# A change to a kernel

A Trainium2 kernel in Tile. Each change is traced through the code before it is run; then its result is given, and at the end why.

## The reference

~~~python
import math
import jax, jax.numpy as jnp
from jax import lax
import numpy as np
D_MODEL = 2048
BATCH = 1
SEQ = 1024
DEPTH = 1
D_MIX = D_MODEL
SB_HEADS = 8
SB_HEAD_DIM = 128
SB_WIDTH = SB_HEADS * SB_HEAD_DIM
DF_HEADS = 8
DF_QK_DIM = 64
DF_V_DIM = 2 * DF_QK_DIM
DF_WIDTH = DF_HEADS * DF_V_DIM
ROPE_DIM = DF_QK_DIM // 4
ROPE_THETA = 500000.0
PLE_DIM = 256
Q_BLOCK = 128
NORM_EPS = 1e-6
SUBLN_EPS = 1e-5
LAMBDA_STD = 0.1
IN_SIZES = (SB_WIDTH, SB_WIDTH, SB_WIDTH, SB_WIDTH,
            DF_HEADS * 2 * DF_QK_DIM, DF_HEADS * 2 * DF_QK_DIM,
            DF_WIDTH, DF_WIDTH)
IN_COLS = sum(IN_SIZES)
kernel_name = "hybrid_stickbreak_diffattn_ple"
def rmsnorm(x, g, eps=NORM_EPS):
    xf = x.astype(jnp.float32)
    y = xf * lax.rsqrt(jnp.mean(xf * xf, axis=-1, keepdims=True) + eps)
    return (y * g.astype(jnp.float32)).astype(x.dtype)
def partial_rope(x, pos):
    half = ROPE_DIM // 2
    inv_freq = ROPE_THETA ** (-jnp.arange(0, ROPE_DIM, 2, dtype=jnp.float32) / ROPE_DIM)
    ang = pos.astype(jnp.float32)[:, None] * inv_freq[None, :]
    cos = jnp.cos(ang)[:, None, None, :].astype(x.dtype)
    sin = jnp.sin(ang)[:, None, None, :].astype(x.dtype)
    x1 = x[..., :half]
    x2 = x[..., half:ROPE_DIM]
    rot = jnp.concatenate([x1 * cos - x2 * sin, x2 * cos + x1 * sin], axis=-1)
    return jnp.concatenate([rot, x[..., ROPE_DIM:]], axis=-1)
def stick_breaking_attention(q, k, v):
    B, S, H, Dh = q.shape
    nb = S // Q_BLOCK
    scale = Dh ** -0.5
    kpos = jnp.arange(S)
    qb = q.reshape(B, nb, Q_BLOCK, H, Dh).transpose(1, 0, 2, 3, 4)
    def block(args):
        qi, bi = args
        z = jnp.einsum('bqhd,bkhd->bhqk', qi, k).astype(jnp.float32) * scale
        qpos = bi * Q_BLOCK + jnp.arange(Q_BLOCK)
        mask = kpos[None, :] < qpos[:, None]
        log_not_beta = jnp.where(mask, -jax.nn.softplus(z), 0.0)
        later = lax.cumsum(log_not_beta, axis=3, reverse=True) - log_not_beta
        w = jnp.where(mask, jnp.exp(jax.nn.log_sigmoid(z) + later), 0.0)
        return jnp.einsum('bhqk,bkhd->bqhd', w.astype(v.dtype), v)
    out = lax.map(block, (qb, jnp.arange(nb)))
    return out.transpose(1, 0, 2, 3, 4).reshape(B, S, H, Dh)
def differential_attention(q, k, v, lam):
    B, S, H, _, dq = q.shape
    nb = S // Q_BLOCK
    scale = dq ** -0.5
    kpos = jnp.arange(S)
    qb = q.reshape(B, nb, Q_BLOCK, H, 2, dq).transpose(1, 0, 2, 3, 4, 5)
    def block(args):
        qi, bi = args
        s = jnp.einsum('bqhcd,bkhcd->bhcqk', qi, k).astype(jnp.float32) * scale
        qpos = bi * Q_BLOCK + jnp.arange(Q_BLOCK)
        mask = kpos[None, :] <= qpos[:, None]
        pr = jax.nn.softmax(jnp.where(mask, s, -jnp.inf), axis=-1)
        a = pr[:, :, 0] - lam * pr[:, :, 1]
        return jnp.einsum('bhqk,bkhd->bqhd', a.astype(v.dtype), v)
    out = lax.map(block, (qb, jnp.arange(nb)))
    return out.transpose(1, 0, 2, 3, 4).reshape(B, S, H, v.shape[-1])
def setup_inputs(seed: int = 0) -> dict:
    key = jax.random.key(seed)
    ks = jax.random.split(key, 16)
    f32 = jnp.float32
    nrm = lambda k, shape, scale: jax.random.normal(k, shape, f32) * scale
    return {
        "x": nrm(ks[0], (BATCH, SEQ, D_MODEL), 1.0),
        "p": nrm(ks[1], (DEPTH, BATCH, SEQ, PLE_DIM), 1.0),
        "norm_mix_g": 1.0 + nrm(ks[2], (DEPTH, D_MODEL), 0.02),
        "w_in": nrm(ks[3], (DEPTH, D_MODEL, IN_COLS), D_MODEL ** -0.5),
        "lambda_q1": nrm(ks[4], (DEPTH, DF_QK_DIM), LAMBDA_STD),
        "lambda_k1": nrm(ks[5], (DEPTH, DF_QK_DIM), LAMBDA_STD),
        "lambda_q2": nrm(ks[6], (DEPTH, DF_QK_DIM), LAMBDA_STD),
        "lambda_k2": nrm(ks[7], (DEPTH, DF_QK_DIM), LAMBDA_STD),
        "subln_g": 1.0 + nrm(ks[8], (DEPTH, DF_V_DIM), 0.02),
        "w_out": nrm(ks[9], (DEPTH, D_MIX, D_MODEL), D_MIX ** -0.5),
        "norm_ple_g": 1.0 + nrm(ks[10], (DEPTH, D_MODEL), 0.02),
        "w_ple_gate": nrm(ks[11], (DEPTH, D_MODEL, D_MODEL), D_MODEL ** -0.5),
        "w_ple_proj": nrm(ks[12], (DEPTH, PLE_DIM, D_MODEL), PLE_DIM ** -0.5),
        "norm_final_g": 1.0 + nrm(ks[13], (D_MODEL,), 0.02),
    }
def reference(x, p, norm_mix_g, w_in, lambda_q1, lambda_k1, lambda_q2, lambda_k2, subln_g,
              w_out, norm_ple_g, w_ple_gate, w_ple_proj, norm_final_g):
    B, S, _ = x.shape
    pos = jnp.arange(S)
    split_at = [int(v) for v in np.cumsum(IN_SIZES)[:-1]]
    h = x
    for i in range(DEPTH):
        lambda_init = 0.8 - 0.6 * math.exp(-0.3 * i)
        hn = rmsnorm(h, norm_mix_g[i])
        proj = hn @ w_in[i]
        sb_q, sb_k, sb_v, sb_g, df_q, df_k, df_v, df_g = jnp.split(proj, split_at, axis=-1)
        sb_shape = (B, S, SB_HEADS, SB_HEAD_DIM)
        sb_out = stick_breaking_attention(sb_q.reshape(sb_shape), sb_k.reshape(sb_shape),
                                          sb_v.reshape(sb_shape)).reshape(B, S, SB_WIDTH)
        qk_shape = (B, S, DF_HEADS, 2, DF_QK_DIM)
        dq = partial_rope(df_q.reshape(qk_shape), pos)
        dk = partial_rope(df_k.reshape(qk_shape), pos)
        lam = (jnp.exp(jnp.sum(lambda_q1[i] * lambda_k1[i]).astype(jnp.float32))
               - jnp.exp(jnp.sum(lambda_q2[i] * lambda_k2[i]).astype(jnp.float32))
               + lambda_init)
        df_out = differential_attention(dq, dk, df_v.reshape(B, S, DF_HEADS, DF_V_DIM), lam)
        df_out = rmsnorm(df_out, subln_g[i], SUBLN_EPS) * (1.0 - lambda_init)
        df_out = df_out.reshape(B, S, DF_WIDTH)
        mixed = jnp.concatenate([sb_out * jax.nn.silu(sb_g), df_out * jax.nn.silu(df_g)], axis=-1)
        h = h + mixed @ w_out[i]
        gate = jax.nn.sigmoid(rmsnorm(h, norm_ple_g[i]) @ w_ple_gate[i])
        h = h + gate * (p[i] @ w_ple_proj[i])
    return rmsnorm(h, norm_final_g)
_drawn_inputs = setup_inputs
def setup_inputs(seed=0):
    import zlib
    import numpy as np
    out = dict(_drawn_inputs(seed))
    spreads = {}
    factors = {'norm_mix_g': 3.93,
     'lambda_k1': 6.312,
     'lambda_q2': 6.707,
     'subln_g': 69.371,
     'norm_ple_g': 200.0,
     'norm_final_g': 21.283,
     'p': 3.172,
     'w_ple_gate': 4.517,
     'w_ple_proj': 3.175}
    for name, (base, spread) in spreads.items():
        noise = np.random.default_rng([zlib.crc32(name.encode()), seed]).standard_normal(out[name].shape)
        drawn = base * np.exp(spread * noise) if base else spread * noise
        out[name] = __import__('jax').numpy.asarray(drawn.astype(out[name].dtype))
    for name, factor in factors.items():
        out[name] = (out[name] * factor).astype(out[name].dtype)
    return out
~~~

## The kernel

This version passes the check below. Parts that the changes do not touch are left out, as marked.

~~~python
import math
from collections import deque
from contextlib import ExitStack
from functools import partial
import numpy as np
import concourse.bass as bass
import concourse.tile as tile
from concourse import mybir
from concourse import bacc as _bacc
from concourse.bass_utils import run_bass_kernel_spmd
F32 = mybir.dt.float32
F32R = mybir.dt.float32r
# ... lines 13 to 16 left out
P = 128
D = 2048
S = 1024
HALF = 512
NK = D // P
H = 8
SB_SCALE = 128.0 ** -0.5
DF_SCALE = 64.0 ** -0.5
ORDER = [hd for j in range(8) for hd in (H + j, j)]
NVG = 2 * H
EARLY = ORDER[-2:]
KT = [2 * pc + k2 + 8 * kh for pc in range(4) for k2 in range(2) for kh in range(2)]
EPS = 1e-6
SUB_EPS = 1e-5
PRIO = 300
GVT = 1, 2, 3, 4, 5, 6, 7, 8, 14, 15, 16, 17
GLAT = {'S4': 4, 'S1': 4, 'S2': 4}
# ... lines 34 to 53 stand in the diff
}
LAM0 = 0.8 - 0.6 * math.exp(0.0)
NEG = -1.0e30
def build(nc, tc, ap):
    with ExitStack() as ctx:
        _body(ctx, nc, tc, ap)
def _body(ctx, nc, tc, ap):
    PSUM = bass.MemoryType.PSUM
    const = ctx.enter_context(tc.tile_pool(name="const", bufs=1))
    xp = ctx.enter_context(tc.tile_pool(name="xp", bufs=1))
    wp = ctx.enter_context(tc.tile_pool(name="wp", bufs=2))
    ev = ctx.enter_context(tc.tile_pool(name="ev", bufs=1))
    pp = ctx.enter_context(tc.tile_pool(name="pp", bufs=2, space=PSUM))
    dram = ctx.enter_context(tc.tile_pool(name="dram", bufs=1, space=bass.MemoryType.DRAM))
    V, G, A, T = nc.vector, nc.gpsimd, nc.scalar, nc.tensor
    gvec = const.tile([P, 3, NK], F32, name="gvec", tag="gvec")
# ... lines 70 to 75 left out
    ones = onesr.bitcast(F32)
    G.memset(ones, 1.0 / P)
    eps6 = const.tile([P, 1], F32, name="eps6", tag="eps6")
    G.memset(eps6, EPS)
    eps5 = const.tile([P, 1], F32, name="eps5", tag="eps5")
    G.memset(eps5, SUB_EPS)
# ... lines 82 to 93 left out
        V.tensor_scalar(lam, lam, LAM0, None, op0=ALU.add)
    lastadd, lastx, lastw, lastsig = [None], [None], [None], [None]
    def rstd_from(ms, scale, eps_t, eps, out, t):
        A.activation(out, ms, AF.Ln, bias=eps_t[:, 0:1], scale=scale)
        A.activation(out, out, AF.Exp, scale=-0.5)
        V.scalar_tensor_tensor(t, ms, eps / scale, out, op0=ALU.add, op1=ALU.mult)
        V.scalar_tensor_tensor(t, t, -0.5 * scale, out, op0=ALU.mult, op1=ALU.mult)
        V.scalar_tensor_tensor(out, t, 1.5, out, op0=ALU.add, op1=ALU.mult)
    class SumSq:
        def __init__(self, pool, tag, bufs=1, sq=("sq", 2)):
            self.sq = sq
            self.acc = pool.tile([P, HALF], F32, name="ssq", tag=tag, bufs=bufs)
            self.first = True
            self.tail = []
        def add(self, t, eng=G):
            if self.first:
                A.activation(self.acc, t, AF.Square)
                self.first = False
            else:
                s = ev.tile([P, HALF], F32, name="sq", tag=self.sq[0], bufs=self.sq[1])
                A.activation(s, t, AF.Square)
                lastadd[0] = eng.tensor_tensor(self.acc, self.acc, s, op=ALU.add)
# ... lines 116 to 120 left out
        def rstd(self, pool, tag):
            ps = pp.tile([P, HALF], F32, name="ssps", tag="t")
            n = len(self.tail)
            T.matmul(ps, ones, self.acc, start=True, stop=n == 0)
            for i, s in enumerate(self.tail):
                T.matmul(ps, ones, s, start=False, stop=i == n - 1)
            out = pool.tile([P, HALF], F32, name="rstd", tag=tag, bufs=1)
            rstd_from(ps, 1.0 / NK, eps6, EPS, out, self.acc)
            return out
    def split_scaled(kt, src, gcol, place=None):
# ... lines 131 to 136 left out
        else:
            lastx[0] = A.activation(h, src, AF.Copy, scale=gcol)
# ... lines 139 to 208 left out
    def unit(X, acc=None, mid=None):
        if acc is None:
            acc = [pp.tile([P, HALF], F32, name=f"acc{c}", tag="acc", bufs=2) for c in range(2)]
        for pc in range(4):
# ... lines 213 to 215 left out
            for c in range(2):
                for j in range(4):
                    k2, kh = j // 2, j % 2
                    xh, xl = X[pc * 2 + k2 + 8 * kh]
                    first = pc == 0 and j == 0
                    last = pc == 3 and j == 3
                    T.matmul(acc[c], hi[:, k2, kh, c, :], xh, start=first, stop=False)
# ... lines 223 to 226 left out
    mixed_d = dram.tile([2, NK, P, HALF], F32, name="mixed_d", tag="mixed_d")
# ... lines 228 to 231 left out
    h_d = dram.tile([2, NK, P, HALF], F32, name="h_d", tag="h_d")
    part_d = dram.tile([8, P, HALF], F32, name="part_d", tag="part_d")
    half_d = dram.tile([2, NK, P, HALF], F32, name="half_d", tag="half_d")
# ... lines 235 to 238 left out
    def mixed(half, hd, t):
        ph, second, i = hd % H // 4, hd < H, hd % 4
        S1, S2, S3, S4 = [comb_d[ph, j, i] for j in range(4)]
        if half == 1 or second:
            nc.sync.dma_start(mixed_d[half, hd], t)
        if half == 1:
            n = ev.tile([P, HALF], F32, name="neg", tag="xt", bufs=4)
            A.activation(n, t, AF.Copy, scale=-1.0)
            if second:
                G.dma_start(S4, n, accum_op=ALU.add)
            else:
                for d in (S2, S3, S4):
                    nc.sync.dma_start(d, n)
            return
        if second:
            G.dma_start(S1, t, accum_op=ALU.add)
        else:
            nc.sync.dma_start(S1, t)
            G.dma_start(S3, t, accum_op=ALU.add)
        G.dma_start(S2, t, accum_op=ALU.add)
        G.dma_start(S4, t, accum_op=ALU.add)
    def attention(at, pz, half, hd, q, qz, K, KL, VV, sg, vg, rcol):
# ... lines 261 to 271 left out
        sqs = {}
        def scores(c, rb):
# ... lines 274 to 293 left out
            def masked():
                mask = masks
                if rb == 3:
                    zm = ev.tile([P, P], F32, name="zm", tag="zm", bufs=1)
                    V.tensor_tensor(zm, z[:, 2 * P:3 * P], mask, op=ALU.add)
                    mask = zm
                V.tensor_tensor(z[:, rs], z[:, rs], mask, op=ALU.add)
            side.later(TICK["sb_stick"][0], masked)
            return z
        def weights(rb, c):
# ... lines 304 to 306 left out
            if sb:
                def one():
                    pt = at.tile([P, S], F32, name="pt", tag="pt")
                    bt = row_block("bt", rb)
                    A.activation(pt[:, off + 1:nkey], z[:, off:nkey - 1], AF.Sigmoid, scale=rcol[:, 0, rb:rb + 1])
                    A.activation(bt[:, vw], z[:, vw], AF.Sigmoid, scale=rcol[:, 1, rb:rb + 1])
# ... lines 313 to 321 left out
                for dt, fn in zip(TICK["sb_stick"][1:], (one, two, three)):
                    side.later(dt, fn)
                return
            def top():
# ... lines 326 to 331 left out
                side.later(TICK["df_soft"][1], partial(one, mx))
            def one(mx):
# ... lines 334 to 337 left out
                A.activation(et[:, vw], z[:, vw], AF.Exp, bias=mx[:, 0:1], scale=-1.0, accum_out=l[:, c:c + 1])
                es[rb, c] = et, l[:, c:c + 1]
            def two():
# ... lines 341 to 343 left out
                A.activation(et[:, vw], et[:, vw], AF.Copy, scale=l[:, 0:1])
# ... lines 345 to 349 left out
            side.later(TICK["df_soft"][0], top)
            if c:
                side.later(TICK["df_soft"][2], two)
                side.later(TICK["df_soft"][3], three)
        def values():
            if sb:
                vps = pz.tile([P, 8, P], F32, name="vps", tag="z")[:, 0:4, :]
            else:
                vps = pp.tile([P, 4, P], F32, name="vps", tag="t")
# ... lines 359 to 362 left out
            def low():
                V.tensor_tensor(v[:, 1], vps, v[:, 0].bitcast(F32), op=ALU.subtract)
                if half == 1:
                    G.dma_start(v_d[hd], v.rearrange("p a b c -> p (a b c)"))
            side.later(TICK["vparts"][1], low)
            VV.insert(0, v)
        def turn(pr, g):
            g0 = 2 * (pr + g)
            tp = pp.tile([P, 2, 2 * P], F32, name="tp", tag="t")
# ... lines 372 to 399 left out
        def mix(pr, g):
            if g == 0:
                avs[pr] = pp.tile([P, 4, P], F32, name="av", tag="t")
# ... lines 403 to 436 left out
            def squared():
# ... lines 438 to 443 left out
                sqs[0] = both, sq, sqh
            def low():
                both, sq, sqh = sqs[0]
                sql = ev.tile([P, HALF], F32R, name="sql", tag="xt", bufs=4)
                V.tensor_tensor(sql, sq, sqh.bitcast(F32), op=ALU.subtract)
                sqs[0] = both, sq, sqh, sql
            side.later(TICK["squared"][0], squared)
            side.later(TICK["squared"][1], low)
        def norm():
            rs_, t, sqh, sql = sqs[0]
            msq = pp.tile([P, HALF], F32, name="msq", tag="t")
            T.matmul(msq, onesr, sqh, start=True, stop=False)
            T.matmul(msq, onesr, sql, start=False, stop=True)
            def roots():
                A.activation(rs_, msq, AF.Ln, bias=eps5[:, 0:1], scale=1.0)
                A.activation(rs_, rs_, AF.Exp, scale=-0.5)
# ... lines 460 to 473 left out
        if sb:
            t0 = tick("turn") + 2 * tick("lag") - 64
            ss, t1, tv = [[t0 - tick("lag") + t] for t in tick("sb_scores")], t0 + tick("sb_turn")[half] - 15, tick("sb_v")
        else:
            t0 = tick("turn") - 32
            ss = [[t0 + t for t in tick("df_scores")[2 * rb:2 * rb + 2]] for rb in range(4)]
            t1, tv = t0 + tick("df_turn")[half], t0 + tick("df_v")
# ... lines 481 to 488 left out
        if not sb:
            steps.append((t0 - 21.5, partial(A.preload_act_table_set, LOGS)))
            steps.append((t0 + 12, partial(A.preload_act_table_set, SIGS)))
            if half == 0 and hd == ORDER[-2]:
                steps.append((t0 + tick("df_norm") - 2.1, partial(A.preload_act_table_set, LOGS)))
            steps.append((t0 + tick("df_norm"), norm))
        return steps
    with tc.tile_pool(name="at", bufs=2) as at, tc.tile_pool(name="pz", bufs=2, space=PSUM) as pz:
# ... lines 497 to 500 left out
        PLACE = {
            "A11": [("x", kt) for kt in KT[0:4]],
            "A12": [("x", kt) for kt in KT[4:8]],
            "S2": [("x", kt) for kt in KT[8:12]],
            "S4": [("x", kt) for kt in KT[12:16]],
            "S1": [("at", t) for t in ("q", "k", "k2", "v2")],
            "S3": [("at", t) for t in ("v", "pt", "pt", "q")],
            "A22": [("at", t) for t in ("k", "k2", "v2", "v")],
# ... lines 509 to 513 left out
        class Seven:
# ... lines 515 to 531 left out
            def split(self, nm, i, hi, lo, gain=None, raw=None, apart=False):
# ... lines 533 to 535 left out
                else:
                    A.activation(hi, raw, AF.Copy, scale=gain)
# ... lines 538 to 547 left out
            def product(self, u, ph, nm, o, start, tick=False):
                wh, wl = self.wq.pop((u, ph, nm))
                for k in range(4):
                    xh, xl = self.XC[nm, k]
                    w = slice(k * P, k * P + P)
                    T.matmul(o, wh[:, w], xh, start=start and k == 0, stop=False, skip_group_check=True)
                    T.matmul(o, wh[:, w], xl, start=False, stop=False, skip_group_check=True)
                    T.matmul(o, wl[:, w], xh, start=False, stop=k == 3, skip_group_check=True)
                    if tick:
                        side.tick()
            def load(self, u, parts=((0, slice(0, 4 * P)), (1, slice(0, 4 * P))), between=None):
# ... lines 559 to 561 left out
                for i, nm in enumerate(("A11", "A12")):
# ... lines 563 to 573 left out
            def begin(self):
# ... lines 575 to 578 left out
                for n, (ph, u) in enumerate(self.units):
                    for nm, fn in self.sources(n):
                        self.todo.append(((u, ph, nm), nm == "S4", fn, partial(self.wload, n + 2, 22) if nm == "S4" else None))
# ... lines 582 to 600 left out
            def sources(self, n):
# ... lines 602 to 615 left out
                own = [("A11", lambda: self.B[11]), ("A12", lambda: self.B[21])] if ph else []
                return own + [("S2", t2), ("S1", lambda: self.T["T1"]), ("S3", t3), ("S4", lambda: b22_), ("A22", t4)]
            def whigh(self):
# ... lines 619 to 628 left out
                if minus:
                    A.activation(t[:, 0], src, AF.Copy, scale=-1.0)
# ... lines 631 to 686 left out
        gneg = ev.tile([P, NK], F32, name="gneg", tag="zm", bufs=1)
# ... lines 688 to 697 left out
        def split1(c, i):
            nm = ("A11", "A12")[c]
# ... lines 700 to 873 left out
        gv.after = after
# ... lines 875 to 977 left out
        side.add([(t, gv.xq.popleft()[1]) for t in GVT[-len(gv.xq):]])
# ... lines 979 to 982 left out
                ps = pp.tile([P, HALF], F32, name="ssps", tag="t")
# ... lines 984 to 1006 left out
        wide.append(ev.tile([P, S], BF16, name="wide", tag="sq", bufs=2))
# ... lines 1008 to 1027 left out
        def load_operand(ph, nm, i, eng=nc.sync):
# ... lines 1029 to 1102 left out
        op.after = after
# ... lines 1104 to 1125 left out
        def begun():
# ... lines 1127 to 1135 left out
        G.memset(qzt.bitcast(F32), 0.0)
        for half in (1, 0):
            X = X0 if half == 0 else X1
            for hd in ORDER:
# ... lines 1140 to 1150 left out
                if half == 1 and hd == ORDER[-1]:
                    def swap(pc):
                        for i, kt in enumerate((pc * 2, pc * 2 + 8, pc * 2 + 1, pc * 2 + 9)):
                            side.add([(TICK["x0"][pc][i], load_x0(kt))])
                    side.add([(8 * pc + 7, partial(swap, pc)) for pc in range(4)])
                def store_k(hd=hd, qk=qk, half=half):
                    if half == 1:
                        G.dma_start(k_d[hd].rearrange("p (a b) -> p a b", a=2), qk[1][:, :, 0:HALF])
                        if hd >= H:
                            G.dma_start(kl_d[hd - H], qk["kl"][:, 0, :])
# ... lines 1161 to 1167 left out
                acc = [pp.tile([P, HALF], F32, name=f"acc{c}", tag="acc", bufs=2) for c in range(2)]
                if sb:
                    def taken(c, acc=acc, qk=qk, rstd=rstd, store_k=store_k):
# ... lines 1171 to 1187 left out
                        side.later(TICK["sb_split"][0], lambda: A.copy(t[:, 0, :HALF], f))
                        side.later(TICK["sb_split"][1], low)
                    if half == 0 and hd == ORDER[-1]:
                        last_steps()
                else:
                    def taken(c, acc=acc, qk=qk, store_k=store_k, cs=cs):
# ... lines 1194 to 1228 left out
                side.add([(t, partial(taken, c)) for c, t in enumerate(TICK[seam + "taken"])])
# ... lines 1230 to 1233 left out
                if half == 0:
                    k2 = at.tile([P, 2, HALF], F32R, name="k2", tag="k2")
                    v2 = at.tile([P, 2, 4, P], F32R, name="v2", tag="v2")
                    def load_kv(k2=k2, v2=v2, KL=KL, hd=hd):
                        G.dma_start(k2.rearrange("p a b -> p (a b)"), k_d[hd])
                        if hd >= H:
                            G.dma_start(KL[:, 1, :], kl_d[hd - H])
                        G.dma_start(v2.rearrange("p a b c -> p (a b c)"), v_d[hd])
                    side.add([(TICK["kv"], load_kv)])
                    K.append(k2)
                    VV.append(v2)
                side.add([(t, fn) for t, fn in zip(TICK["sb_vg" if sb else "df_vg"],
# ... lines 1246 to 1256 left out
        for u in range(0, 8, 2):
            for nm in ("A11", "A12"):
                if nm == "A11":
                    aa = []
                for i in range(2):
                    if nm == "A11":
                        aa.append(pp.tile([P, HALF], F32, name="pa", tag="acc", bufs=2))
                    product(u + i, 0, nm, aa[i], nm == "A11", tick=True)
                    n = 2 * u + i + 2 * (nm == "A12")
                    o = ev.tile([P, HALF], F32, name="hc", tag="xt", bufs=4) if n < 9 else ftile()
                    A.copy(o, aa[i])
                    if nm == "A12":
# ... lines 1269 to 1275 left out
        gneg = ev.tile([P, NK], F32, name="gneg", tag="zm", bufs=1)
# ... lines 1277 to 1280 left out
        first = {}
        def first_load(u, nm, ks):
            if u < 8:
                if u == 7 and nm == "A12":
                    t = at.tile([P, 4 * P], F32, name="wraw1", tag="awl")
                else:
                    if (u, ks) == (0, 0):
                        first[nm] = wp.tile([P, 2, 4 * P], F32, name="wraw", tag="wraw", bufs=2)
                    t = first[nm][:, ks, :]
                raws.setdefault((u, nm), []).append(t)
                nc.sync.dma_start(t, wg(u, ks, 11 if nm == "A11" else 21))
            if ks and (u == 7 and nm == "A12" or u == 8 and nm == "A11"):
                first.pop(nm)
# ... lines 1294 to 1297 left out
        def last_load(u, nm):
            if u < 8:
                w = wp.tile([P, 2, 4 * P], F32, name="wraw", tag="wraw", bufs=2)
                raws[u, nm] = [w[:, ks, :] for ks in range(2)]
                nc.sync.dma_start(w, tw_d[u, int(nm == "A22")])
        def second_load(u, ks, b):
            nc.sync.dma_start(raws[u % 2, ks, b], wg(u, ks, b))
        def second_hook(u, ks):
            if (u, ks) == (6, 1):
                last_load(0, "S3")
                last_load(0, "A22")
# ... lines 1309 to 1312 left out
        def second_diffs(u, ks):
# ... lines 1314 to 1322 left out
            def store():
                eng = A if u else G
                eng.dma_start(tw_d[u, 0][:, ks, :], b12)
                eng.dma_start(tw_d[u, 1][:, ks, :], b21)
# ... lines 1327 to 1329 left out
        for u in range(8):
            for nm in ("A11", "A12"):
# ... lines 1332 to 1334 left out
        for u in range(8):
            for nm in ("S2", "S1", "S4"):
                for ks in range(2):
                    fn = {"S2": partial(second_diffs, u, ks), "S1": lambda u=u, ks=ks: raws[u % 2, ks, 11], "S4": lambda u=u, ks=ks: raws[u % 2, ks, 22]}[nm]
                    gate_weights.append(((u, "g" + nm, ks), nm == "S4", fn, partial(second_hook, u, ks) if nm == "S4" else None))
        for u in range(8):
            for nm in ("S3", "A22"):
# ... lines 1342 to 1345 left out
        op.ended = {b: lambda nm=nm: [first_load(0, nm, ks) for ks in range(2)] for b, nm in ((12, "A11"), (21, "A12"))}
        prev = None
        def sums(u, hq, a2, b1):
# ... lines 1349 to 1352 left out
            def one():
                A.activation(b2, b2, AF.Copy, scale=gb)
                V.scalar_tensor_tensor(b2, a2, ga, b2, op0=ALU.mult, op1=ALU.add)
                store("S1", b2)
                V.tensor_tensor(a2, a2, a1, op=ALU.subtract)
                store("S3", a2)
            def two():
                V.scalar_tensor_tensor(a1, a1, ma, b2, op0=ALU.mult, op1=ALU.add)
                store("S2", a1)
                V.scalar_tensor_tensor(b1, b1, mb, a1, op0=ALU.mult, op1=ALU.add)
                store("S4", b1)
            return one, two
        hrows = {}
        def rest_of(st_, first):
            u, ph, b, c, s1, u2, hq = st_
            nm, o_, t, hf, ch = ("A22", b, s1, 0, u) if first else ("S4", c, u2, 1, u + 8)
# ... lines 1369 to 1372 left out
            if (ph, hf, ch) == (1, 1, 15):
                hi, lo = op.places(GPLACE["A12"][7], "gA12")
                op.soon.append((op.slot + 1, partial(op.split, "gA12", 7, hi, lo, gvec[:, 1, 15:16], o, True)))
            if ph == 1:
                hrows[u, hf] = o
                if not first:
# ... lines 1379 to 1413 left out
        for ph in range(2):
            for u in range(8):
# ... lines 1416 to 1421 left out
                if ph:
                    a = pp.tile([P, HALF], F32, name="pa", tag="acc", bufs=2)
                    prod(u, ph, "A11", a, True)
# ... lines 1425 to 1430 left out
                if ph == 0 and u % 3 == 0:
                    b, c = [pp.tile([P, HALF], F32, name="pb", tag="acc", bufs=2) for _ in range(2)]
                else:
                    b = pz.tile([P, 2, HALF], F32, name="pbc", tag="z")[:, 0, :]
                    c = pp.tile([P, HALF], F32, name="pc", tag="t")
                hq = at.tile([P, 2, HALF], F32, name="hq", tag="qz") if ph else None
                prod(u, ph, "S2", b, True)
# ... lines 1438 to 1441 left out
                def p2():
                    prod(u, ph, "A12", a, False)
# ... lines 1444 to 1448 left out
                else:
                    if prev:
                        rest_of(prev, True)
                    prod(u, ph, "S1", c, True)
                    if prev:
                        rest_of(prev, False)
                def p3():
                    prod(u, ph, "S3", b, False)
# ... lines 1457 to 1464 left out
                if ph:
                    p2()
                    prod(u, ph, "S1", c, True)
                if last:
                    hi, lo = op.places(GPLACE["A11"][7], "gA11")
# ... lines 1470 to 1478 left out
                if ph == 0 and 1 <= u < 5:
                    for nm, i in (("A11", u - 1), ("A12", u - 1)):
# ... lines 1481 to 1485 left out
        def gprod(u, nm, o, start):
            for ks in range(2):
                wh, wl = op.wq.pop((u, "g" + nm, ks))
                for k in range(4):
                    xh, xl = op.XC["g" + nm, 4 * ks + k]
                    w = slice(k * P, k * P + P)
                    T.matmul(o, wh[:, w], xh, start=start and ks + k == 0, stop=False, skip_group_check=True)
                    T.matmul(o, wh[:, w], xl, start=False, stop=False, skip_group_check=True)
                    T.matmul(o, wl[:, w], xh, start=False, stop=ks == 1 and k == 3, skip_group_check=True)
# ... lines 1495 to 1498 left out
        def norm(tiles):
            out = tiles[0]
            ps = pp.tile([P, HALF], F32, name="ssps", tag="t")
            T.matmul(ps, ones, out, start=True, stop=True)
            def roots():
                A.preload_act_table_set("natural_log_exp_and_others")
                A.activation(out, ps, AF.Ln, bias=eps6[:, 0:1], scale=1.0 / NK)
                A.activation(out, out, AF.Exp, scale=-0.5)
            def step():
                t = at.tile([P, HALF], F32, name="nt", tag="sg", bufs=3)
                V.scalar_tensor_tensor(t, ps, EPS * NK, out, op0=ALU.add, op1=ALU.mult)
                V.scalar_tensor_tensor(t, t, -0.5 / NK, out, op0=ALU.mult, op1=ALU.mult)
# ... lines 1511 to 1524 left out
        def gating1(u, c, o, z):
# ... lines 1526 to 1528 left out
            def squared():
                t = hc.pop(u + 8 * c)
                A.activation(o, t, AF.Square)
                (A if c else G).dma_start(h_d[1, u + 8 * c], t)
# ... lines 1533 to 1535 left out
        def p1(u):
            if u % 4 > 1:
                pa[u] = pz.tile([P, 2, HALF], F32, name="paz", tag="z")[:, 0, :]
            else:
                pa[u] = pp.tile([P, HALF], F32, name="pa", tag="acc", bufs=2)
            gprod(u, "A11", pa[u], True)
            s1 = ev.tile([P, HALF], F32, name="s1", tag="sq", bufs=2)
            A.copy(s1, pa[u])
            (G if u == 7 else A).dma_start(part_d[u], s1)
        def p2(u):
            gprod(u, "A12", pa[u], False)
# ... lines 1547 to 1550 left out
        def gate1(u):
            z = pp.tile([P, HALF], F32, name="z", tag="t")
# ... lines 1553 to 1581 left out
        gate_loads("S2", 0, eng=A)
        p1(4)
        gate1(1)
        gate_loads("S2", 4, eng=A)
        p2(3)
        gate1(2)
        gate_loads("S1", 0, eng=A)
# ... lines 1589 to 1604 left out
        def p6(u):
# ... lines 1606 to 1609 left out
            b = pp.tile([P, HALF], F32, name="pb", tag="acc", bufs=2)
            gprod(u, "S2", b, True)
            V.tensor_tensor(w, b, w, op=ALU.add)
            G.dma_start(q_d[u, 0], w)
            parts2[u] = pz.tile([P, 2, HALF], F32, name="pc", tag="z")[:, 0, :], w
        def p5(u):
            c, w = parts2[u]
            gprod(u, "S1", c, True)
            q2 = ftile()
            V.tensor_tensor(q2, c, w, op=ALU.add)
            G.dma_start(q_d[u, 1], q2)
        def p3(u):
            c, w = parts2.pop(u)
            gprod(u, "S4", c, False)
            z = pp.tile([P, HALF], F32, name="z", tag="t")
# ... lines 1625 to 1631 left out
        for u in range(8):
# ... lines 1633 to 1637 left out
            if u == 6:
                gate_loads("S3", 0)
# ... lines 1640 to 1670 left out
        s2 = ev.tile([P, HALF], F32, name="s2", tag="ssq")
        more = deque()
        Q = HALF // 2
        TQ = [slice(0, Q), slice(Q, HALF)]
        flat = ap["out"].rearrange("a b -> (a b)")
        out_f = flat[0:D * (S - Q)].rearrange("(f t) -> f t", t=S - Q)
        out_t = flat[D * (S - Q):D * S].rearrange("(t f) -> t f", f=D)
        def final(r, u):
            t = hpair[u][:, :, TQ[0]]
            V.tensor_tensor(t, t, r.unsqueeze(1).to_broadcast([P, 2, Q]), op=ALU.mult)
            nc.sync.dma_start(out_f.rearrange("(a k p) t -> k p a t", a=2, p=P)[u][:, :, TQ[0]], t)
        def final1(ch, u_):
            t = ftile()
            nc.sync.dma_start(t, h_d[1, ch])
            def fn():
                V.scalar_tensor_tensor(t, t, gvec[:, 2, ch:ch + 1], sums1[0], op0=ALU.mult, op1=ALU.mult)
                nc.sync.dma_start(out_f[ch * P:ch * P + P, Q:], t)
# ... lines 1688 to 1692 left out
        def gating0(u, c, o, z):
# ... lines 1694 to 1698 left out
            def squared():
                if u == 0 and c == 1:
                    A.activation(s2, t, AF.Square)
                else:
                    A.activation(o, t, AF.Square)
                    op.soon.append((op.slot + 1, lambda: V.tensor_tensor(s2, s2, o, op=ALU.add)))
                A.activation(t, t, AF.Copy, scale=gvec[:, 2, u + 8 * c:u + 8 * c + 1])
            op.soon.extend([(op.slot + 1, lambda: A.activation(o, o, AF.Sigmoid)), (op.slot + 2, gate), (op.slot + 3, squared)])
        zs, bs = {}, {}
        def begin(u):
            bs[u] = pp.tile([P, HALF], F32, name="pb", tag="acc", bufs=2)
            gprod(u, "S3", bs[u], True)
# ... lines 1711 to 1713 left out
            z = pp.tile([P, HALF], F32, name="z1", tag="t")
# ... lines 1715 to 1724 left out
        for u in range(6):
# ... lines 1726 to 1729 left out
            gprod(u, "A22", bs[u], False)
# ... lines 1731 to 1748 left out
        W = {(u, nm, ks): op.wq.pop((u, "g" + nm, ks)) for u in (6, 7) for nm in ("S3", "A22") for ks in range(2)}
        z = {u: pz.tile([P, 2, HALF], F32, name="ple", tag="z") for u in (6, 7)}
        b, sqs, ms = {}, {}, {}
        def partly(u, nm, tq, between=None):
            if nm == "S3":
                b[u] = pp.tile([P, Q], F32, name="pbq", tag="acc", bufs=2)
            o, ts = b[u], TQ[tq]
            for ks in range(2):
# ... lines 1757 to 1759 left out
                for k in range(4):
                    xh, xl = op.XC["g" + nm, 4 * ks + k]
                    w = slice(k * P, k * P + P)
                    first = nm == "S3" and ks + k == 0
                    T.matmul(o, wh[:, w], xh[:, ts], start=first, stop=False, skip_group_check=True)
                    T.matmul(o, wh[:, w], xl[:, ts], start=False, stop=False, skip_group_check=True)
                    T.matmul(o, wl[:, w], xh[:, ts], start=False, stop=ks == 1 and k == 3, skip_group_check=True)
        def begun(u, c, tq):
# ... lines 1768 to 1776 left out
            o, t = qs[u][c][:, ts], hpair[u][:, c, ts]
            V.tensor_tensor(o, o, z[u][:, c, ts], op=ALU.mult)
            V.tensor_tensor(t, t, o, op=ALU.add)
        def squared(u, c, tq):
            t = hpair[u][:, c, TQ[tq]]
            s = sqs[u, c, tq] = ev.tile([P, Q], F32, name="sq", tag="sm", bufs=5)
            if (u, c, tq) == (7, 0, 1):
                V.tensor_tensor(s, t, t, op=ALU.mult)
            else:
                A.activation(s, t, AF.Square)
        def gained(u, c, tq):
            t = hpair[u][:, c, TQ[tq]]
            A.activation(qs[u][c][:, TQ[1]] if tq else t, t, AF.Copy, scale=gvec[:, 2, u + 8 * c:u + 8 * c + 1])
        def mean(*es):
            ms[0] = pp.tile([P, Q], F32, name="ssps", tag="t")
            T.matmul(ms[0], ones, s2[:, TQ[0]], start=True, stop=False)
# ... lines 1793 to 1824 stand in the diff
                T.transpose(ps[:, i * P:i * P + P], src[:, Q + j * P:Q + j * P + P], ident)
        def leave(ps, o, j, eng):
            if eng is A:
# ... lines 1828 to 1835 stand in the diff
        begun(6, 1, 0)
        sigm(6, 1, 0)
        partly(7, "S3", 0)
        for c in (1, 0):
            ple(0, 7, c, z[7][:, c, :])
        begun(7, 1, 0)
        ended(6, 1, 0)
        late.popleft()()
        squared(6, 1, 0)
        sigm(7, 1, 0)
        gained(6, 1, 0)
        partly(6, "A22", 0)
        ended(7, 1, 0)
        late.popleft()()
        begun(6, 0, 0)
# ... lines 1851 to 1853 left out
        partly(7, "A22", 0)
        ended(6, 0, 0)
        late.popleft()()
        begun(7, 0, 0)
        squared(6, 0, 0)
        sigm(7, 0, 0)
        partly(6, "S3", 1)
# ... lines 1861 to 1864 left out
        begun(6, 1, 1)
        mean((6, 1), (7, 1), (6, 0), (7, 0))
        partly(7, "S3", 1)
# ... lines 1868 to 1870 left out
        begun(7, 1, 1)
# ... lines 1872 to 1875 left out
        partly(6, "A22", 1)
# ... lines 1877 to 1882 left out
        begun(6, 0, 1)
        sigm(6, 0, 1)
        partly(7, "A22", 1, lambda: mean_t((6, 1), (7, 1)))
# ... lines 1886 to 1888 left out
        begun(7, 0, 1)
# ... lines 1890 to 1894 left out
        ps = [pp.tile([P, HALF], F32, name="oa", tag="acc", bufs=2) for _ in range(2)]
        for j in range(2):
            turned(zA[:, j, :], 0, j)
        turned(ps[0], 1, 0)
        mean_t((6, 0))
        turned(ps[1], 1, 1)
        ended(7, 0, 1)
        squared(7, 0, 1)
        gained(7, 0, 1)
        finals(6, 7)
        mean_t((7, 0))
        zB = pz.tile([P, 2, HALF], F32, name="oz", tag="z")
        for j in range(2):
            turned(zB[:, j, :], 2, j)
        root_t()
        for j in range(2):
# ... lines 1911 to 1925 stand in the diff
            w_out, norm_ple_g, w_ple_gate, w_ple_proj, norm_final_g):
    c = np.ascontiguousarray
    a = {}
    a["xT"] = c(x[0].T[:, ::-1])
    a["pT"] = c(p[0, 0].T[:, ::-1])
    a["w_in"] = c(w_in[0].reshape(2, 4, 2, P, 2, 2, 2, 8, P).transpose(4, 7, 5, 1, 3, 2, 0, 6, 8)[:, :, 0].reshape(16, 4, P, 2, 2, 2, P))
    wv = w_in[0].reshape(NK, P, 2, 2, 2, 8, P)[:, :, :, 1]
    a["w_vg"] = c(wv[KT[8:] + KT[:8]].reshape(2, 2, 4, P, 2, 2, 8, P).transpose(4, 6, 0, 1, 3, 5, 2, 7).reshape(16, 2, 2, P, 2, 4 * P))
    a["w_out"] = c(w_out[0].reshape(2, 2, 4, P, 2, 8, P)[::-1].transpose(5, 1, 0, 3, 4, 2, 6).reshape(8, 2, 2, P, 2, 4 * P))
    a["w_gate"] = c(w_ple_gate[0].reshape(2, 2, 4, P, 2, 8, P).transpose(5, 1, 0, 3, 4, 2, 6).reshape(8, 2, 2, P, 2, 4 * P))
    a["w_pp"] = c(w_ple_proj[0].reshape(2, P, 2, 8, P).transpose(3, 1, 0, 2, 4))
    a["gvec"] = c(np.stack([g.reshape(NK, P).T for g in (norm_mix_g[0], norm_ple_g[0], norm_final_g)], axis=1))
    a["subg"] = c(subln_g.reshape(P, 1))
    a["lamv"] = c(np.broadcast_to(np.stack([lambda_q1[0], lambda_k1[0], lambda_q2[0], lambda_k2[0]])[None], (P, 4, 64)))
    a["ident"] = np.eye(P, dtype=np.float32)
# ... lines 1941 to 1959 left out
def kernel(**inputs):
# ... lines 1961 to 1963 left out
    aps["out"] = nc.dram_tensor("out_0_dram", (D, S), F32, kind="ExternalOutput").ap()
# ... lines 1965 to 1971 left out
    f, t = o[:D * (S - q)].reshape(D, S - q), o[D * (S - q):].reshape(q, D)
    o = np.concatenate([f[:, :q], t.T, f[:, q:]], axis=1)
    return np.ascontiguousarray(o[:, ::-1].T)[None]
~~~

## The check

Each version is built for the chip and then run in the instruction-level simulator with its race detector on. The run must end, and the outputs must be finite and agree with the reference within bounds. A version can fail by a data race, a semaphore race, a deadlock, NaN or inf, wrong values, a read of memory that it has not written, or a refusal by the build. The simulator fills memory that was never written with NaN and refuses most reads of bytes that still belong to an earlier tile. Tile gives a tile its slot at its first write; tiles of one tag take their slots in the order in which the code first writes them, while other ready work may be reordered; a deadlock over slots is found when the kernel is built.

## Change 1, to the kernel above

~~~diff
--- before.py
+++ after.py
@@ -34,20 +34,20 @@
 TICK = {
     "sumlag": 2, "gvx": ((22, 27), (80, 85)), "chore": (36, 78, 87), "opx": (8, 12), "turn": 76, "lag": 15, "gap": (4, 6),
     "parts": (1, 2), "vparts": (3, 4), "sums": (0, 2), "squared": (3, 4.5), "norm": (1, 4),
-    "df_scores": (-20, -16, -12, -8, -4, 0, 4, 8), "df_turn": (19, 19), "df_v": -1, "df_norm": 44.5,
-    "sb_scores": (-2, 6, 13.5, 22), "sb_turn": (32, 36), "sb_v": 23, "df_soft": (1, 1.5, 4, 5.5), "sb_stick": (1, 1, 3, 5.5),
-    "taken": (28, 31), "sb_split": (1, 2), "kv": 9, "df_vg": (25, 37, 41, 58, 59.5), "sb_vg": (4, 15, 16, 24, 25.5),
-    "q_turn": (-1.0, 5, 5, 6.5, 10, 12, 13.5), "k_turn": (-4.5, 8, 8.5, 10, 13.5, 15, 16, 17.5),
-    "x0": ((5, 6, 13, 14), (5, 6, 13, 14), (5, 6, 13, 14), (5, 6, 13, 14)),
-    "A11": ((8.5, 13), (9.6, 16), (9.5, 21), (9.6, 23)), "A12": ((18.6, 30), (17.7, 31), (18.5, 35), (18.6, 37)),
-    "S2": ((28.5, 42), (25.6, 43), (33.0, 62), (29.6, 62)), "S4": ((35.5, 64), (38.5, 70), (42.5, 73), (45.5, 75)),
-    "S1": ((56.5, 70), (58.5, 70), (58.5, 76), (75.5, 85)), "S3": ((76, 88), (89.5, 97), (89.6, 99), (86.5, 95)),
-    "A22": ((87, 101), (91, 107), (72, 107), (103, 110)), "wf": (21.5, 25, 33, 45, 49, 61, 66, 77),
-    "begun": (86.5, 91.5, 93.5, 94.5, 93.5), "mid_turn": 76, "mid_lag": 15, "mid_gap": (4, 6),
-    "mid_df_scores": (-20, -16, -12, -8, -4, 0, 4, 8), "mid_df_turn": (19, 19), "mid_df_v": -1, "mid_df_norm": 44.5,
-    "mid_sb_scores": (-2, 6, 13.5, 22), "mid_sb_turn": (32, 36), "mid_sb_v": 23, "mid_taken": (28, 31),
-    "mid_q_turn": (-1.0, 5, 5, 6.5, 10, 12, 13.5), "mid_k_turn": (-4.5, 8, 8.5, 10, 13.5, 15, 16, 17.5), "end_turn": 76,
-    "end_lag": 15, "end_gap": (4, 6), "end_df_scores": (-20, -16, -12, -8, -4, 0, 4, 8), "end_df_turn": (19, 19),
+    "df_scores": (-20, -16, -13, -8, -4, 0, 4, 8), "df_turn": (19, 19), "df_v": -1, "df_norm": 44.5,
+    "sb_scores": (-2, 5.5, 13.5, 22), "sb_turn": (32, 36), "sb_v": 23, "df_soft": (1, 1.5, 4, 5.5),
+    "sb_stick": (1, 1, 3, 5.5), "taken": (28, 31), "sb_split": (1, 2), "kv": 9, "df_vg": (25, 37, 42, 58, 59.5),
+    "sb_vg": (4, 15, 16, 24, 25.5), "q_turn": (-1.0, 5.5, 5, 6.5, 10, 12, 13.5),
+    "k_turn": (-4.5, 8, 8.5, 10, 13.5, 15, 16, 17.5), "x0": ((5, 5, 13, 12), (5, 6, 13, 14), (5, 6, 13, 14), (5, 5, 13, 11)),
+    "A11": ((11.5, 12.5), (9.6, 16), (9.5, 21), (10.1, 23.5)), "A12": ((18.6, 33), (17.7, 31), (18.0, 35), (18.6, 37)),
+    "S2": ((28.5, 42), (25.6, 43), (33.0, 62), (29.6, 62)), "S4": ((35.5, 64), (38.5, 70), (44.5, 75), (45.5, 75)),
+    "S1": ((56.5, 70), (58.5, 70), (58.0, 76), (75.5, 85)), "S3": ((76, 88), (89.5, 97), (89.6, 99), (86.5, 95)),
+    "A22": ((88, 101), (91, 107), (72, 107), (103, 110)), "wf": (21.5, 25, 33, 45, 49, 61, 65.5, 77),
+    "begun": (86.5, 91.5, 93.5, 94.5, 93.5), "mid_turn": 76, "mid_lag": 17, "mid_gap": (4, 6),
+    "mid_df_scores": (-20, -16, -9, -8.5, -1, -0.5, 4, 8), "mid_df_turn": (19, 17), "mid_df_v": -1, "mid_df_norm": 44.5,
+    "mid_sb_scores": (-3, 5, 12.5, 21), "mid_sb_turn": (32, 36), "mid_sb_v": 22, "mid_taken": (28, 31),
+    "mid_q_turn": (-1.5, 4.5, 4.5, 5.5, 9.5, 11.5, 12.5), "mid_k_turn": (-1.5, 8, 8.5, 9, 13.5, 15, 16, 17.5), "end_turn": 76,
+    "end_lag": 15, "end_gap": (4, 6), "end_df_scores": (-23, -16, -15, -8, -4, 0, 4, 8), "end_df_turn": (18.5, 19),
     "end_df_v": -1, "end_df_norm": 44.5, "end_sb_scores": (-2, 6, 13.5, 22), "end_sb_turn": (32, 36), "end_sb_v": 23,
     "end_taken": (28, 31), "end_q_turn": (-1.0, 5, 5, 6.5, 10, 12, 13.5),
     "end_k_turn": (-4.5, 8, 8.5, 10, 13.5, 15, 16, 17.5),
@@ -1793,32 +1793,37 @@
             for e in es:
                 T.matmul(ms[0], ones, sqs.pop(e + (0,)), start=False, stop=e == (7, 0))
         def mean_t(*es):
+            first = 1 not in ms
+            if first:
+                ms[1] = pp.tile([P, 2], F32, name="ssps", tag="t")
+                T.matmul(ms[1], s2[:, Q:Q + P], onezero, start=True, stop=False, skip_group_check=True)
             for j in range(2):
-                if (1, j) not in ms:
-                    ms[1, j] = pp.tile([P, 1], F32, name="ssps", tag="t")
-                    T.matmul(ms[1, j], s2[:, Q + j * P:Q + j * P + P], ones[:, 0:1], start=True, stop=False)
+                o = ms[1][:, j:j + 1]
+                if first and j:
+                    T.matmul(o, s2[:, Q + P:], ones[:, 0:1], start=False, stop=False, skip_group_check=True)
                 for e in es:
-                    T.matmul(ms[1, j], sqs[e + (1,)][:, j * P:j * P + P], ones[:, 0:1], start=False, stop=e == (7, 0))
+                    T.matmul(o, sqs[e + (1,)][:, j * P:j * P + P], ones[:, 0:1], start=False, stop=e == (7, 0), skip_group_check=True)
         def tables(nm):
             A.preload_act_table_set(nm)
         r = ev.tile([P, HALF], F32, name="r2", tag="rstd1", bufs=1)
         rt = ev.tile([P, HALF], F32, name="r3", tag="sq", bufs=2)
         r0, rq, rn = r[:, TQ[0]], r[:, Q:Q + 2], rt[:, Q:Q + 2]
+        onezero = ev.tile([P, 2], F32, name="onezero", tag="zm", bufs=1)
+        G.memset(onezero[:, 0:1], 1.0 / P)
+        G.memset(onezero[:, 1:2], 0.0)
         def root():
             rstd_from(ms[0], 1.0 / NK, eps6, EPS, r0, rt[:, TQ[0]])
         def root_t():
-            for j in range(2):
-                A.activation(rq[:, j:j + 1], ms[1, j], AF.Ln, bias=eps6[:, 0:1], scale=1.0 / NK)
+            A.activation(rq, ms[1], AF.Ln, bias=eps6[:, 0:1], scale=1.0 / NK)
             A.activation(rq, rq, AF.Exp, scale=-0.5)
-            for j in range(2):
-                V.scalar_tensor_tensor(rn[:, j:j + 1], ms[1, j], EPS * NK, rq[:, j:j + 1], op0=ALU.add, op1=ALU.mult)
+            V.scalar_tensor_tensor(rn, ms[1], EPS * NK, rq, op0=ALU.add, op1=ALU.mult)
             V.scalar_tensor_tensor(rn, rn, -0.5 / NK, rq, op0=ALU.mult, op1=ALU.mult)
             V.scalar_tensor_tensor(rq, rn, 1.5, rq, op0=ALU.add, op1=ALU.mult)
         def finals(*us):
             for u in us:
                 final(r0, u)
         BLOCKS = [[(u, 0) for u in range(4)], [(u, 1) for u in range(4)],
-                  [(4, 0), (5, 0), (4, 1), (5, 1)], [(6, 0), (7, 0), (6, 1), (7, 1)]]
+                  [(u, 1) for u in range(4, 8)], [(u, 0) for u in range(4, 8)]]
         def turned(ps, k, j):
             for i, (u, c) in enumerate(BLOCKS[k]):
                 src = qs[u][c] if u > 5 else hpair[u][:, c, :]
@@ -1828,8 +1833,9 @@
                 A.activation(o, ps, AF.Copy, scale=rq[:, j:j + 1])
             else:
                 V.tensor_scalar(o, ps, rq[:, j:j + 1], None, op0=ALU.mult)
-        def out_of(f, n, j):
-            return out_t[j * P:j * P + P, :].rearrange("t (c f) -> t c f", c=2)[:, :, f * P:f * P + n * P]
+        def out_of(k, j):
+            f = (0, D // 2, D // 2 + HALF, HALF)[k]
+            return out_t[j * P:j * P + P, f:f + HALF]
         partly(6, "S3", 0)
         for c in (1, 0):
             ple(0, 6, c, z[6][:, c, :])
@@ -1911,15 +1917,15 @@
             o = wp.tile([P, 2, HALF], F32, name="ow", tag="wraw", bufs=2)
             leave(zA[:, j, :], o[:, 0, :], j, A)
             leave(ps[j], o[:, 1, :], j, V)
-            nc.sync.dma_start(out_of(0, 4, j), o)
+            nc.sync.dma_start(out_t[j * P:j * P + P, :].rearrange("t (c f) -> t c f", c=2)[:, :, 0:HALF], o)
         pt_ = [pp.tile([P, HALF], F32, name="ot", tag="t") for _ in range(2)]
         for j in range(2):
             turned(pt_[j], 3, j)
-        for k, t in ((2, [zB[:, j, :] for j in range(2)]), (3, pt_)):
-            for j in range(2):
+        for j in range(2):
+            for k, t, eng in ((2, zB[:, j, :], A), (3, pt_[j], V)):
                 o = ftile()
-                leave(t[j], o, j, (A, V)[j])
-                nc.sync.dma_start(out_of(2 * k, 2, j), o.rearrange("t (c f) -> t c f", c=2))
+                leave(t, o, j, eng)
+                (A if k == 2 and j == 1 else nc.sync).dma_start(out_of(k, j), o)
         man2.__exit__(None, None, None)
         man.__exit__(None, None, None)
 def _layout(x, p, norm_mix_g, w_in, lambda_q1, lambda_k1, lambda_q2, lambda_k2, subln_g,
~~~

### Trace

1. Hunks in diff order.
 - `TICK`: times only. They place the score, turn, load and weight steps. `mid_lag` goes from 15 to 17, and `q_turn[1]` goes from 5 to 5.5.
 - `mean_t`: two `[P, 1]` PSUM tiles `ms[1, j]` become one `[P, 2]` tile `ms[1]`, tag "t".
 - New tile `onezero`, `[P, 2]`, tag "zm", with two memsets on GpSimd.
 - `root_t`: one Ln and one vector instruction over `[P, 2]`.
 - `BLOCKS[2]` and `BLOCKS[3]` regroup the chunks, and `out_of(k, j)` becomes a contiguous 512-column slice.
 - Final stores: the first one is written out as a rearranged slice, the last four are reordered, and one moves to the ACT queue.

2. `ms[1]`, first call, `mean_t((6, 1), (7, 1))`. `first = 1 not in ms`: the dictionary holds only key 0, set by `mean`, so it is True. The first matmul has stationary `s2[:, 256:384]` (128 columns) and moving `onezero` `[128, 2]`, giving output `[128, 2]`. Column 0 receives the sum over partitions of s2 times 1/128. Column 1 receives s2 times 0, which is 0 for finite s2. `start=True` clears the bits of the bank, then both columns are written and marked.

3. Does any later start wipe column 0? For j=0, `first and j` is 0, and the two sums for (6,1) and (7,1) are added to column 0. For j=1, `T.matmul(o, s2[:, Q + P:], ones[:, 0:1], start=False ...)` adds s2 columns 384 to 511, 128 of them, onto the written zero. Then the two squares' slices `128:256` are added. Only one matmul in the bank has `start=True`, which meets the Trainium skill's rule in "PSUM — Partial Sum Buffer": two open groups in one bank and quadrant may not both clear, and a write without the flag adds where the bit is set. All 128 partitions are output, so the quadrant-wide bits leave no stale partition.

4. Later calls. `mean_t((6, 0))` has first=False and adds one term to each column. `mean_t((7, 0))` passes `stop=True` on column 0, then a `start=False` matmul on column 1 with stop. Does the stop on column 0 disturb column 1? The same page measures `last_mm` as having no effect, and `skip_group_check=True` is on all of them. Each column ends with s2 plus four squares, as before.

5. Operands: fp32 with fp32, sizes K=128, M=128, N=2 or 1, all in SBUF. The output is fp32 in one bank. Legal for TensorE.

6. `onezero`: column 0 is `1.0 / P` and column 1 is 0, both memset in the text before the first call of `mean_t`. The definition of `mean_t` stands earlier, but the name is looked up at the call, in `partly(7, "A22", 1, lambda: mean_t((6, 1), (7, 1)))`, which follows. Both columns are written before the read.

7. Slot of "zm", bufs=1. The earlier holders are `zm` in the attention (`[P, P]`) and `gneg` (`[P, NK]`). `[P, 2]` is smaller, so the space does not grow. Could `gneg` be read after `onezero` takes the slot? The lines after each `gneg` are left out. The printed `sums` multiply by `ma` and `mb`, which belong to the output phase, and the operand pieces of the gate come from those sums. By this place the remaining gate weights are popped in `W = {...}`, and the printed tail uses only `gvec[:, 2, ...]`. No printed later reader of `gneg` exists, and the memsets wait only on earlier readers, so no cycle forms.

8. Slots of "t", two banks. Before, `ms[1, 0]` and `ms[1, 1]` held both until `root_t`. Now one is held. `pt_` takes two after `root_t()`: the first can use the free bank, the second waits for the last read of `ms[1]`, which is `V.scalar_tensor_tensor(rn, ms[1], ...)` in the already issued `root_t`. Its inputs come from finished matmuls. Pressure falls, and no wait closes on itself.

9. `root_t`. `rq` is `r[:, 256:258]` and `rn` is `rt[:, 256:258]`, each `[P, 2]`, matching `ms[1]`. The vector instruction has one PSUM input and one SBUF input, within the one-PSUM-input limit. The formula is the per-column one applied to both. ACT and VectorE reading one bank are ordered by the dependency on `rq`, which Ln and Exp write before V reads it.

10. `BLOCKS`. Chunk (u, c) is feature block u + 8c. Block 0: chunks 0 to 3, columns 0 to 511. Block 1: chunks 8 to 11, columns 1024 to 1535. Block 2: chunks 12 to 15, columns 1536 to 2047. Block 3: chunks 4 to 7, columns 512 to 1023. `f = (0, D // 2, D // 2 + HALF, HALF)[k]` gives 0, 1024, 1536, 512. These agree for k=2 and k=3. The first store's slice `[:, :, 0:HALF]` of `c=2` covers 0 to 511 and 1024 to 1535, with o[:,0] from block 0 (`zA`) and o[:,1] from block 1 (`ps`). The whole row is covered once.

11. Is block 2 transposed too early? It now reads `qs[6][1]` and `qs[7][1]`, while `turned(zB[:, j, :], 2, j)` comes after `gained(7, 0, 1)`. `gained(u, c, 1)` writes `qs[u][c][:, TQ[1]]`, the slice read. The calls for (6,1) and (7,1) at tq 1 are in omitted lines. Their chunks enter the mean before (7,0), and only `root_t()` stands between block 2 and the point where block 3 formerly read all four, with no `gained` printed there. So those calls precede `turned(zB, 2)`, unless they sit in unseen callbacks. Chunks 4 and 5 with c=1 are in `hpair`, read by the old block 2 at the same place.

12. Last loop. j=0: (2, zB0, A), (3, pt_0, V). j=1: (2, zB1, A), (3, pt_1, V). Four `ftile()` calls as before, each `[P, HALF]` and filled by `leave` from a `[P, HALF]` source; the destination is `[128, 512]`. `zB[:, 0]` and `zB[:, 1]` lie in separate banks of the two-bank tile, and each `pt_` has its own. The scale `rq[:, j:j + 1]` follows the token block. The ACT store is an HWDGE copy without a cast, and Tile's dependency on `o` gives it its wait. The destinations are disjoint.

13. `TICK` scores. `mid_df_scores` is (-20, -16, -9, -8.5, -1, -0.5, 4, 8). Each score takes a "z" slot of 2. The third and fourth, 0.5 apart, take both; softmax steps come at +1 and +1.5, so both are freed by about -6.5, before -1. The pair at -1 and -0.5 is free before 4. `end_df_scores` has -23, -16, -15, -8: at most two are live. Score order by rb and c is kept in every tuple.

14. `mid` stick-breaking: t0 = 76 + 34 - 64 = 46, and the scores stand at 46 - 17 + (-3, 5, 12.5, 21) = 26, 34, 41.5, 50 against the old 25, 33, 40.5, 49. `sb_v` at 22 stays before 26, as 23 stayed before 25, so the "z" order is kept. t1 = 46 + 36 - 15 = 67 for half 1. The last score at 50 plus 5.5 is 55.5, before 67.

15. Is `q_turn` (-1.0, 5.5, 5, 6.5, ...) an inverted pair? Entries 1 and 2 were tied at 5 and now run in reverse. The steps they drive are in omitted lines. The printed lines do not show a dependence between them, and this remains open. In `x0`, (5, 5, 13, 12) and (5, 5, 13, 11) move one split from 6 to 5 and swap the splits of two different kt. Small shifts in `A11` to `A22` keep each pair's load before its split (11.5 < 12.5, 10.1 < 23.5, 44.5 < 75, 88 < 101).

16. Weighing. The riskiest new access is the joint accumulation in `ms[1]`. It is closed by the single `start=True` matmul against `onezero`, which writes both columns. Placement of outputs and slot pressure both check out. What remains is the unseen `q_turn` inversion and unseen readers of "zm", neither shown to be a fault. The forecast is a pass.

Verdict before the run: it passes the check (chance of passing: 80 in 100).

### Result

The version passed the check. It also gave the right result on a Trainium2 chip.

## Why change 1 passed

A near version gave wrong values:

~~~text
output 0 (1, 1024, 2048): relative error 6.561e-01 (under 2e-2 is asked for); farthest at (0, 701, 1260): 301.2689514160156 for 97.5721435546875
~~~

From that version to this one (the hunks that bear on the fault; one other is left out):

~~~diff
--- before.py
+++ after.py
@@ -1797,8 +1797,9 @@
             if first:
                 ms[1] = pp.tile([P, 2], F32, name="ssps", tag="t")
+                T.matmul(ms[1], s2[:, Q:Q + P], onezero, start=True, stop=False, skip_group_check=True)
             for j in range(2):
                 o = ms[1][:, j:j + 1]
-                if first:
-                    T.matmul(o, s2[:, Q + j * P:Q + j * P + P], ones[:, 0:1], start=True, stop=False, skip_group_check=True)
+                if first and j:
+                    T.matmul(o, s2[:, Q + P:], ones[:, 0:1], start=False, stop=False, skip_group_check=True)
                 for e in es:
                     T.matmul(o, sqs[e + (1,)][:, j * P:j * P + P], ones[:, 0:1], start=False, stop=e == (7, 0), skip_group_check=True)
@@ -1808,4 +1809,7 @@
         rt = ev.tile([P, HALF], F32, name="r3", tag="sq", bufs=2)
         r0, rq, rn = r[:, TQ[0]], r[:, Q:Q + 2], rt[:, Q:Q + 2]
+        onezero = ev.tile([P, 2], F32, name="onezero", tag="zm", bufs=1)
+        G.memset(onezero[:, 0:1], 1.0 / P)
+        G.memset(onezero[:, 1:2], 0.0)
         def root():
             rstd_from(ms[0], 1.0 / NK, eps6, EPS, r0, rt[:, TQ[0]])
~~~

Most fragile is `mean_t`, now keeping two open sums in the two columns of one PSUM tile. The near version gave each column its own `start=True` matmul. The j=1 start cleared the written-bits of the whole bank, so column 0 kept its data but lost its bit. The next `start=False` matmul on it, in `mean_t((6, 0))`, overwrote `s2` and the (6, 1) and (7, 1) squares. Only (6, 0) and (7, 0) remained, so the inverse root came out too large.

The message fits. With `[:, ::-1]`, token 701 is position 322. If the omitted `q` equals `Q` = 256, that is row 66 of the transposed part, in the j=0 block. 301.27 / 97.57 is about 3.09; keeping two of sixteen equal chunks would give about 2.83.

Here `T.matmul(ms[1], s2[:, Q:Q + P], onezero, start=True, ...)` is the only clear: it writes column 0 and puts a marked zero in column 1, and `if first and j:` adds with `start=False`. The deciding rule is a skill page's: `first_mm` clears the written-bits, not the data, of the 2 KiB bank in each written quadrant, and a later matmul without it overwrites where the bit is clear. In the kernel before the change, two separate `[P, 1]` tiles protected the sums by lying in separate banks.

The trace in hindsight. Steps 2 to 4 decided it. Step 11 is false in "only `root_t()` stands between": the loop with two `leave` calls and a store per j, and the `pt_` tiles, stand there too; none is a printed `gained`, so its end survives. Step 13's "+1 and +1.5" misses nesting: `one` is queued inside `top`, so likely +2.5, giving -6 for the second score, still before -1. Steps 7, 11, 13 and 15 leaned on omitted lines: `gneg` readers, the `gained` calls, `side.later`, the meaning of the load pairs. The pass settles the open `q_turn` and "zm" doubts for the check; the chip run gave the right result too.

To carry over. When separate PSUM accumulators are merged into columns of one tile, count the `start=True` matmuls in that bank and quadrant while any sum is open: there should be one, issued first, with later columns starting on clear bits or a written zero, or (trn2 only) none, with the region memset to 0 first.
